# Transformer block with attention, gated recurrence, SwiGLU feed-forward and final scaling

A Trainium2 kernel in Tile, and a series of changes to it. Each change is traced through the code, then its result is given.

The kernel projects 1024 tokens of width 1024 into an attention branch and a gated recurrent branch, merges both through sigmoid gates, and follows with `w_out`, a feed-forward stage and later norms. In the projections and the feed-forward, each fp32 operand is split into a high and a low part, and three matmuls on `pe` rebuild the product; `act`, `dve` and `pool` split operands and combine results, while `nc.sync` moves data to and from DRAM tiles. The feed-forward uses seven products per unit instead of eight: `lefts` prepares weight factors in `ORDER`, `unit` consumes them through `next_left`, and `RIGHT` splits the activation factors out of `xs`, whose halves are updated in place. `Ring` objects hand out tags in turn from pools with `bufs=1`, so a tile gets its slot at its first write, once the earlier tile of that tag has been released. Tile derives the waits between engines from the recorded reads and writes.

## The inputs

The reference program's inputs, by name, type and shape:

~~~text
x: float32 [1, 1024, 1024]
p: float32 [1, 1, 1024, 256]
norm_mix: float32 [1, 1024]
w_in: float32 [1, 1024, 5632]
hg_lb: float32 [2, 512]
hg_norm: float32 [1, 128]
w_a_up: float32 [1, 512, 1024]
w_b_up: float32 [1, 512, 1024]
w_out: float32 [1, 1024, 1024]
norm_ffn: float32 [1, 1024]
w_gu: float32 [1, 1024, 5632]
w_down: float32 [1, 2816, 1024]
norm_ple: float32 [1, 1024]
w_pe: float32 [1, 256, 1024]
w_pg: float32 [1, 1024, 1024]
norm_final: float32 [1024]
~~~

## The kernel

This version passes the check below. Parts that the changes do not touch are left out, as marked.

~~~python
import math
from collections import deque
from contextlib import ExitStack
from itertools import chain, islice
import numpy as np
import concourse.bass as bass
import concourse.tile as tile
from concourse import mybir
from concourse._compat import with_exitstack
F32 = mybir.dt.float32
F32R = mybir.dt.float32r
U8 = mybir.dt.uint8
AF = mybir.ActivationFunctionType
ALU = mybir.AluOpType
PSUM = bass.MemoryType.PSUM
DRAM = bass.MemoryType.DRAM
P = 128
S = 1024
D = 1024
KD = D // P
NTOK = S // P
AW = 512
NPAIR = 4
HB = 4
FH = 2816
NF = FH // P
ORDER = (1, 5, 7, 2, 3, 4, 6)
DOWN_ORDER = (1, 5, 2, 6, 3, 7, 4)
NH = NF // 2
PARTS = ((0, 4), (4, 4), (8, 3))
WARM = 12
NSTART, NTOGETHER = 4, 3
LEAD, EVERY = (1, 1), (1, 2)
Y_ROW, Y_PV, Y_START = (0.4, 0.9), (0.6, 0.8), 0.5
SCALE_A, SCALE_B = 0.9, (1.6, 1.3, 1.3, 1.3, 1.0)
EPS = 1e-6
LEVELS = (1, 2, 4, 8, 16, 32, 64)
V_MIX, V_FFN, V_PLE, V_FIN, V_LB0, V_LB1, V_HGN = 0, 8, 16, 24, 32, 36, 40
NVEC = 41
class Ring:
    count = 0
    def __init__(self, pool, tags):
        self.pool, self.tags, self.n = pool, list(tags), 0
    def next(self, shape, dtype, name):
        tag = self.tags[self.n % len(self.tags)]
        self.n += 1
        Ring.count += 1
        return self.pool.tile(list(shape), dtype, tag=tag, name=f"{name}_{Ring.count}")
class Then:
    def __init__(self, first, n, rest):
        self.rings = [first] * n + [rest]
    def next(self, *args):
        return (self.rings.pop(0) if len(self.rings) > 1 else self.rings[0]).next(*args)
class Filler:
    def __init__(self):
        self.queue, self.credit = deque(), 0.0
    def add(self, gen):
        self.queue.append(gen)
        return gen
    def step(self):
        gen = self.queue[0]
        try:
            return next(gen)
        except StopIteration:
            self.queue.popleft()
            return 0.0
    def run(self, us):
        self.credit += us
        while self.queue and self.credit > 0:
            self.credit -= self.step()
        if not self.queue:
            self.credit = 0.0
    def finish(self, gen=None):
        while self.queue if gen is None else gen in self.queue:
            self.step()
    def along(self, steps, scale):
        for us in steps:
            self.run(us * scale)
def drain(gen):
    for _ in gen:
        pass
def beside(steps, prep):
    for us in steps:
        next(prep, None)
        yield us
    drain(prep)
@with_exitstack
def block_kernel(ctx: ExitStack, tc: tile.TileContext, a: dict, out: bass.AP):
    nc = tc.nc
    pe, dve, act, pool = nc.tensor, nc.vector, nc.scalar, nc.gpsimd
    cp = ctx.enter_context(tc.tile_pool(name="cp", bufs=1))
    sm = ctx.enter_context(tc.tile_pool(name="sm", bufs=8))
    sb = ctx.enter_context(tc.tile_pool(name="sb", bufs=1))
    ps = ctx.enter_context(tc.tile_pool(name="ps", bufs=1, space=PSUM))
    dr = ctx.enter_context(tc.tile_pool(name="dr", bufs=1, space=DRAM))
    def ring(ids):
        return Ring(sb, [f"s{i}" for i in ids])
    def half_ring(ids):
        return Ring(sb, [f"h{i}" for i in ids])
    def pring(*tags):
        return Ring(ps, tags)
    ident = cp.tile([P, P], F32, name="ident")
    ones = cp.tile([P, P], F32, name="ones")
    lmask = cp.tile([P, len(LEVELS), P // 2], U8, name="lmask")
    vec = cp.tile([P, NVEC], F32, name="vec")
    eps = cp.tile([P, 1], F32, name="eps")
    ones_r = cp.tile([P, P], F32R, name="ones_r")
# ... lines 108 to 110 left out
    def f32(t):
        return t.bitcast(F32)
    RAW, HI, LO = ring(range(0, 3)), ring(range(3, 6)), ring([8, 6, 7])
    def weight(src, shape, hi_ring=None, lo_ring=None):
        raw = RAW.next(shape, F32, "wr")
        nc.sync.dma_start(raw, src)
        hi = (hi_ring or HI).next(shape, F32R, "wh")
        lo = (lo_ring or LO).next(shape, F32R, "wl")
        pool.tensor_scalar(hi, raw, 1.0, 0.0, ALU.mult, ALU.add)
        dve.tensor_sub(lo, raw, f32(hi))
        return hi, lo
    def weight_parts(src, shape):
        raw, hi, lo = RAW.next(shape, F32, "wr"), HI.next(shape, F32R, "wh"), LO.next(shape, F32R, "wl")
        def part(j):
            ks = slice(4 * j, 4 * j + 4)
            nc.sync.dma_start(raw[:, ks], src[:, ks])
            pool.tensor_scalar(hi[:, ks], raw[:, ks], 1.0, 0.0, ALU.mult, ALU.add)
            dve.tensor_sub(lo[:, ks], raw[:, ks], f32(hi)[:, ks])
        return (hi, lo), part
    def gemm_steps(dst, w, x, c0, n, ks, first=True, last=True):
        hi, lo = w
        for k in ks:
            xh, xl = x[k]
            pe.matmul(dst, hi[:, k, :], xh[:, c0 : c0 + n], start=first and k == ks[0], stop=False)
            pe.matmul(dst, hi[:, k, :], xl[:, c0 : c0 + n], start=False, stop=False)
            pe.matmul(dst, lo[:, k, :], xh[:, c0 : c0 + n], start=False, stop=last and k == ks[-1])
            yield 3 * 0.214 * n / 512
    def gemm(*args, **kw):
        drain(gemm_steps(*args, **kw))
    def newton(y, acc, tmp):
        dve.tensor_mul(tmp, y, y)
        dve.scalar_tensor_tensor(tmp, tmp, -0.5, acc, op0=ALU.mult, op1=ALU.mult)
        return dve.scalar_tensor_tensor(y, tmp, 1.5, y, op0=ALU.add, op1=ALU.mult)
    def rstd_rep(dst, sq, bank, inv, t1, t2, first=True):
        pe.matmul(bank, ones, sq, start=first, stop=True)
        act.activation(dst, bank, AF.Abs_reciprocal_sqrt, bias=eps, scale=inv)
        read = act.activation(t1, bank, AF.Identity, bias=eps, scale=inv)
        return read, newton(dst, t1, t2)
    def split(src, hr, lr):
        h, l = hr.next([P, S], F32R, "h"), lr.next([P, S], F32R, "l")
        act.copy(h, src)
        dve.tensor_sub(l, src, f32(h))
        return h, l
    def split_gain(src, gcol, hi, lo):
        act.activation(hi, src, AF.Identity, scale=vec[:, gcol : gcol + 1])
        dve.scalar_tensor_tensor(lo, src, vec[:, gcol : gcol + 1], f32(hi), op0=ALU.mult, op1=ALU.subtract)
    halves = c0, c1 = slice(0, 512), slice(512, 1024)
    def block(slots, src, eng=dve):
        t = slots.next([P, 2, 512], F32R, "B")
        act.copy(t[:, 0], src)
        eng.tensor_sub(t[:, 1], src, f32(t)[:, 0])
        return t[:, 0], t[:, 1]
    def right_b11(f, i, n, slots):
        return block(slots, f[i][:, c0])
    def right_t1(f, i, n, slots, eng=dve):
        dve.tensor_sub(f[i][:, c0], f[i][:, c1], f[i][:, c0])
        return block(slots, f[i][:, c0], eng)
    def right_t3(f, i, n, slots, eng=dve):
        pool.tensor_sub(f[i][:, c1], f[i + n][:, c1], f[i][:, c1])
        return block(slots, f[i][:, c1], eng)
    def right_b21(f, i, n, slots):
        return block(slots, f[i + n][:, c0])
    def right_b22(f, i, n, slots):
        return block(slots, f[i + n][:, c1])
    def right_t4(f, i, n, slots, t2=None, eng=dve):
        if t2 is None:
            t2 = f[i + n][:, c1]
            pool.tensor_sub(t2, t2, f[i][:, c0])
        dve.tensor_sub(f[i + n][:, c0], f[i + n][:, c0], t2)
        return block(slots, f[i + n][:, c0], eng)
    def right_t2(f, i, n, slots, t2=None, eng=dve):
        return block(slots, f[i + n][:, c1] if t2 is None else t2, eng)
    RIGHT = {1: right_b11, 5: right_t1, 7: right_t3, 2: right_b21, 3: right_b22, 4: right_t4, 6: right_t2}
    def product_part(dst, q, right, more, first, last):
        for k, (bh, bl) in enumerate(right):
            end = last and k == len(right) - 1
            pe.matmul(dst, q[:, 0, k], bh, start=first and not more and k == 0, stop=False, skip_group_check=more)
            pe.matmul(dst, q[:, 0, k], bl, start=False, stop=False, skip_group_check=more)
            pe.matmul(dst, q[:, 1, k], bh, start=False, stop=end, skip_group_check=more)
    def winograd(units, qr, sr, after=()):
        def lefts():
            for src0, src1, n in units:
                w0, w1 = RAW.next([P, 2 * n, P], F32, "w0"), RAW.next([P, 2 * n, P], F32, "w1")
                nc.sync.dma_start(w0, src0)
                nc.sync.dma_start(w1, src1)
                a11, a12, a21, a22 = w0[:, :n], w0[:, n:], w1[:, :n], w1[:, n:]
                s12, s34 = sr.next([P, 2, n, P], F32, "s12"), sr.next([P, 2, n, P], F32, "s34")
                s1, s2, s3, s4 = s12[:, 0], s12[:, 1], s34[:, 0], s34[:, 1]
                pool.tensor_add(s1, a21, a22)
                pool.tensor_sub(s3, a11, a21)
                pool.tensor_sub(s2, s1, a11)
                pool.tensor_sub(s4, a12, s2)
                left = {1: a11, 2: a12, 3: s4, 4: a22, 5: s1, 6: s2, 7: s3}
                for m in ORDER:
                    q = qr.next([P, 2, n, P], F32R, "q")
                    act.copy(q[:, 0], left[m])
                    dve.tensor_sub(q[:, 1], left[m], f32(q)[:, 0])
                    yield q
        left_gen, ahead, unit_gen = chain(lefts(), after), [], iter(enumerate(units))
        banks = (pring("b0", "b1", "b2", "ov"), pring("pt0", "pt1", "sp"))
        def lead():
            ahead.extend(islice(left_gen, len(qr.tags) - len(ahead)))
        def next_left():
            lead()
            return ahead.pop(0)
        def product(dst, n, right, more):
            product_part(dst, next_left(), right[:n], more, True, True)
        def unit(right, tr):
            i, (_, _, n) = next(unit_gen)
            if i % 2 == 0:
                b1, b2, b3, b4 = (banks[0].next([P, 512], F32, "u") for _ in range(4))
            else:
                b1, b2 = (banks[1].next([P, 512], F32, "u") for _ in range(2))
                b34 = banks[1].next([P, 2, 512], F32, "u")
                b3, b4 = b34[:, 0], b34[:, 1]
            m, v = tr.next([P, 2, 512], F32, "m"), tr.next([P, 2, 512], F32, "v")
            bank = {1: b1, 2: b1, 3: b4, 4: b3, 5: b4, 6: b2, 7: b3}
            kept = {1: m[:, 0], 5: m[:, 1]}
            m57, u = v[:, 0], v[:, 1]
            for j in ORDER:
                product(bank[j], n, right[j], j in (2, 3, 4))
                if j in kept:
                    act.copy(kept[j], bank[j])
                if j == 7:
                    dve.tensor_add(m57, b3, kept[5])
                if j == 6:
                    dve.tensor_add(u, b2, kept[1])
                yield j, {2: b1, 3: b4, 4: b3, 7: m57, 6: u}.get(j)
        return unit, next_left, lead
    H = ring(range(9, 25))
    SQ = ring([47])
    MS = pring("pt0")
    TMP = ring([37, 38])
    EV = half_ring([0, 1, 2])
    sg_dram = dr.tile([16, P, S], F32, name="sg_dram")
    def gate_row(j):
        return (j % 2) * 8 + j // 2
    XR, SQT = ring(range(25, 33)), ring([39, 40])
# ... lines 249 to 251 left out
    scratch = cp.tile([P, 1], F32, name="scratch")
    act.activation(scratch, eps, AF.Square)
    warm = MS.next([P, 512], F32, "warm")
    for _ in range(WARM):
        pe.matmul(warm[:, :P], ones, ones, start=True, stop=True)
    w_start = [weight_parts(a["w_in"][20 + t], [P, KD, P]) for t in range(NTOGETHER)]
    both = ps.tile([P, 2, 512], F32, tag="sp", name="start")
    banks = [ps.tile([P, 512], F32, tag=t, name=f"start_{t}") for t in ("b0", "b1", "b2", "ov")]
    banks = [banks[:2], banks[2:], [both[:, 0], both[:, 1]]]
    TB = {5: (33, 34, 35, 36), 7: (41, 42, 43, 44), 4: (25, 26, 27, 45), 6: (32, 29, 30, 48)}
    right = {j: [None] * 4 for j in TB}
    def start_rights(j, i):
        for k in {5: (i,), 7: (i + 4,)}.get(j, ()):
            act.activation(xr8[k], xr8[k], AF.Identity, scale=vec[:, V_MIX + k : V_MIX + k + 1])
        right[j][i] = RIGHT[j](xr8, i, 4, ring([TB[j][i]]))
    def latest(engine):
        return next(i for i in reversed(nc.cur_bb.bb.instructions) if i.engine == engine)
    for k in range(KD):
        xr = XR.next([P, S], F32, "xr")
        h, l = H.next([P, S], F32R, "xh"), H.next([P, S], F32R, "xl")
        for c, cs in enumerate(halves if k == 0 else [slice(0, S)]):
            nc.sync.dma_start(xr[:, cs], a["xT"][k][:, cs])
            if k == 0:
# ... lines 275 to 279 left out
            split_gain(xr[:, cs], V_MIX + k, h[:, cs], l[:, cs])
        xg.append((h, l))
        xr8.append(xr)
        if k == 0:
            w_start[2][1](0)
# ... lines 285 to 292 left out
        for ((hi, lo), _), bs in zip(w_start, banks):
            for b, cs in zip(bs, halves):
                pe.matmul(b, hi[:, k, :], h[:, cs], start=k == 0, stop=False)
                pe.matmul(b, hi[:, k, :], l[:, cs], start=False, stop=False)
                pe.matmul(b, lo[:, k, :], h[:, cs], start=False, stop=k == KD - 1)
        if k == 6:
            nc.sync.dma_start(ident, a["ident"])
# ... lines 300 to 302 left out
    rs = ring([46]).next([P, S], F32, "rs")
    t1, t2 = TMP.next([P, S], F32, "t"), TMP.next([P, S], F32, "t")
    for c in range(2):
        cs = slice(c * 512, c * 512 + 512)
        scale_read, _ = rstd_rep(rs[:, cs], sqs[:, cs], MS.next([P, 512], F32, "ms"), 1.0 / D, t1[:, cs], t2[:, cs])
    with tc.issue_after(last_sum.ins):
        w_next = weight(a["w_in"][20 + NTOGETHER], [P, KD, P], ring([45]), ring([48]))
        last_split = latest(last_sum.ins.engine)
    with tc.issue_after(last_split), tc.issue_after(last_square.ins):
        for i in range(4):
            start_rights(5, i)
    banks.append([ps.tile([P, 512], F32, tag=t, name=f"start_{t}") for t in ("pt1", "pt0")])
    for b, cs in zip(banks[-1], halves):
        gemm(b, w_next, xg, cs.start, 512, range(KD))
    GT = ring([37, 38, 39])
    for t, bs in enumerate(banks):
        ev = GT.next([P, S], F32, "gt")
        for c, cs in enumerate(halves):
            emptied = dve.tensor_mul(ev[:, cs], bs[c], rs[:, cs])
            first_emptied = emptied if t < 2 else first_emptied
        nc.sync.dma_start(sg_dram[gate_row(t)], ev)
    MM = pring("b0", "b1", "b2", "sp", "ov")
    QK, VR, PT = ring(range(25, 34)), ring([39, 37, 38, 40, 36, 2, 5, 7]), ring([45, 48])
    PR = (ring([34, 35]), ring(range(41, 45)))
    OT = half_ring([3])
    ya_dram = dr.tile([NPAIR, P, S], F32, name="ya_dram")
    yb_dram = dr.tile([HB, P, S], F32, name="yb_dram")
    qk_dram = dr.tile([2 * NPAIR, P, S], F32, name="qk_dram")
    hg_dram = {n: dr.tile([HB, P, S], F32, name=f"hg{n}_dram") for n in "fkqg"}
    def proj_chunk(dst, w, c):
        cs = slice(c * 512, c * 512 + 512)
        b = MM.next([P, 512], F32, "mm")
        yield from gemm_steps(b, w, xg, c * 512, 512, range(KD))
        dve.tensor_mul(dst, b, rs[:, cs])
    def qk_parts(p, h, res):
        q, kh, kl = res[p, h] = [QK.next([P, S], F32R, name) for name in ("q", "kh", "kl")]
        both, rows = (slice(0, 64), slice(64, 128)), slice(64 * h, 64 * h + 64)
        for o in both:
            nc.sync.dma_start(f32(kl)[o], qk_dram[2 * p + 1][rows])
        for cs in halves:
            raw = EV.next([P, 512], F32, "qr")
            for o in both:
                nc.sync.dma_start(raw[o], qk_dram[2 * p][rows, cs])
            yield
            act.copy(q[:, cs], raw)
            act.copy(kh[:, cs], f32(kl)[:, cs])
            yield
            dve.tensor_sub(q[64:, cs], raw[64:], f32(q)[64:, cs])
            dve.tensor_sub(kl[:, cs], f32(kl)[:, cs], f32(kh)[:, cs])
            yield
    def nat_gemm(b, wts, t):
        ts_ = slice(t * P, (t + 1) * P)
        for k in range(KD):
            hi, lo = wts[k // 4]
            xh, xl = xg[k]
            pe.matmul(b, xh[:, ts_], hi[:, k % 4, :], start=(k == 0), stop=False)
            pe.matmul(b, xh[:, ts_], lo[:, k % 4, :], start=False, stop=False)
            pe.matmul(b, xl[:, ts_], hi[:, k % 4, :], start=False, stop=(k == KD - 1))
            yield 3 * 0.107
    def v_gemm(half, vs):
        wts = [weight(a["w_v"][half, j], [P, 4, 256]) for j in range(2)]
        for t in range(NTOK):
            if t % 2 == 0:
                vs.append(VR.next([P, 2, 4, 2, 64], F32R, "v"))
            v = vs[-1]
            b = MM.next([P, 512], F32, "mm")[:, :256]
# ... lines 369 to 374 left out
            )
    def gate_gemm(j, w=None):
        w = w or weight(a["w_in"][20 + j], [P, KD, P])
        for c in range(2):
            ev = EV.next([P, 512], F32, "gt")
            yield from proj_chunk(ev, w, c)
            nc.sync.dma_start(sg_dram[gate_row(j)][:, c * 512 : c * 512 + 512], ev)
    SEG = {1: (256,), 2: (256,), 3: (384,), 4: (512,), 5: (512, 256), 6: (512, 256), 7: (512, 384), 8: (512, 512)}
    def attend_rows(g, qkh, rows):
        q, kh, kl = qkh
        pr2 = None
        for i in range(4 * g, 4 * g + 4):
            n = (i + 1) * P
            sp = ps.tile([P, S], F32, tag="sp", name=f"sp{Ring.count}")
            k0 = 0
            for w in SEG[i + 1]:
                ks = slice(k0, k0 + w)
                pe.matmul(sp[:, ks], q[:, i * P : i * P + P], kh[:, ks], start=True, stop=False)
                pe.matmul(sp[:, ks], q[:, i * P : i * P + P], kl[:, ks], start=False, stop=True)
                k0 += w
            if g:
                pr = PR[1].next([P, S], F32, "p")
            elif i % 2 == 0:
                pr2 = PR[0].next([P, 2, 512], F32, "p")
                pr = pr2[:, 0]
            else:
                pr = pr2[:, 1]
            m = sm.tile([P, 1], F32, tag="m", name="m")
            den = sm.tile([P, 1], F32, tag="den", name="den")
            rd = sm.tile([P, 1], F32, tag="rd", name="rd")
# ... lines 405 to 413 left out
    def attend_values(p, h, g, rows, vs):
        hh = (2 * p + h) % 4
        s_, o_ = slice(64 * h, 64 * h + 64), slice(64 - 64 * h, 128 - 64 * h)
        ov = ps.tile([P, 512], F32, tag="ov", name=f"ov{p}{h}{g}")
        nj = 4 * g + 4
        def pv(j, c0, pth):
            lv = vs[j // 2][:, j % 2, hh].rearrange("p a d -> p (a d)")
            pe.matmul(ov[:, c0:], lv, pth[:, 0, c0:], start=(j == 0), stop=False)
            pe.matmul(ov[:, c0:], lv, pth[:, 1, c0:], start=False, stop=(j == nj - 1))
        behind = None
        for j in range(nj):
            i0 = max(0, j - 4 * g)
            pt = ps.tile([P, 512], F32, tag=f"pt{j % 2}", name=f"pt{p}{h}{g}{j}")
# ... lines 427 to 442 left out
    def together(values, rows, lead, every):
        yield from islice(rows, lead)
        for n, us in enumerate(values):
            yield us
            if n % every == every - 1:
                yield from islice(rows, 1)
        yield from rows
    HP = pring("sp", "pt0", "pt1", "ov")
    VN = ring([39, 37, 38, 40])
    FR, QR, GR, KR = ring([25, 29]), ring([26, 30]), ring([27, 28]), ring([33, 34])
    GS, AR = ring([31, 32]), ring([41, 7])
    QD, KN, ST = ring([42, 43]), ring([44]), ring([45])
    N1, N2, N3 = ring([48]), ring([47]), ring([36])
    def ib_gemm(half, vn):
        wts = [weight(a["w_ib"][half, j], [P, 4, 256]) for j in range(2)]
        vn += [VN.next([P, 4, 256], F32, "vn") for _ in range(2)]
        for t in range(NTOK):
            b = MM.next([P, 512], F32, "mm")[:, :256]
            yield from nat_gemm(b, wts, t)
            act.activation(vn[t // 4][:, t % 4, :], b, AF.Identity, scale=rn[:, t : t + 1])
    def hg_parts(hd):
        res = {n: r.next([P, S], F32, n) for n, r in (("f", FR), ("k", KR), ("q", QR), ("g", GR))}
        for n, t in res.items():
            nc.sync.dma_start(t, hg_dram[n][hd])
        return res
# ... lines 468 to 482 left out
    def double(hl, res):
        view = lambda t: t.rearrange("p (n two h) -> p n two h", two=2, h=hl)
        whole = res["whole"][hl].rearrange("p (n two) -> p n two", two=2)
        kv, qv = view(res["k"]), view(res["qd"])
        eng = pool if hl == LEVELS[-1] else dve
        for t, half in ((kv, 0), (qv, 1)):
            by = whole[:, :, 1 - half : 2 - half]
            eng.tensor_mul(t[:, :, half, :], t[:, :, half, :], by if hl == 1 else by.to_broadcast([P, S // (2 * hl), hl]))
# ... lines 491 to 568 left out
    lb, oml = cp.tile([P, HB], F32, name="lb"), cp.tile([P, HB], F32, name="oml")
    e0, e1 = cp.tile([P, HB], F32, name="e0"), cp.tile([P, HB], F32, name="e1")
# ... lines 571 to 595 left out
    TG, EO = ring([37, 38, 39]), ring([40, 47, 8])
    def proj_dst(j):
        if j < 8:
            return qk_dram[j]
        return hg_dram["fg"[j % 2]][j // 2 - 4] if j < 16 else hg_dram["q"][j - 16]
    rn = cp.tile([P, NTOK], F32, name="rn")
# ... lines 602 to 632 left out
    MA, YA = ring(range(17, 25)), ring(range(9, 17))
    ya, ma = [], []
    def gates_a(d0):
        for d in range(d0, d0 + 4):
            ma.append(MA.next([P, S], F32, "ma"))
            nc.sync.dma_start(ma[d], sg_dram[d])
        for m in ma[d0:]:
            act.activation(m, m, AF.Sigmoid)
    def ya_parts():
        for j in range(NPAIR):
            yr = RAW.next([P, S], F32, "yr")
            nc.sync.dma_start(yr, ya_dram[j])
            ya.append(split(yr, YA, YA))
        yield 0.0
    def merge_a(d):
        w = weight(a["w_up"][d][:, :4], [P, 4, P])
        if d % 4 == 0:
            gates_a(d)
        m = ma[d]
        for c, cs in enumerate(halves):
            b = MM.next([P, 512], F32, "mm")
            yield from gemm_steps(b, w, ya, c * 512, 512, range(4))
            dve.tensor_mul(m[:, cs], b, m[:, cs])
    fill = Filler()
    gates = iter(range(NSTART, 16))
    def add_gates(n=None):
        for j in islice(gates, n):
            fill.add(gate_gemm(j))
# ... lines 661 to 663 left out
    MM = pring("b0", "b1", "b2")
    NB = ring([47]).next([P, S], F32, "nb")
    nc.sync.dma_start(NB, a["nb"])
    drain(v_gemm(0, vs[0]))
    RAW, HI, LO = ring([0, 1]), ring([3, 4]), ring([8, 6])
# ... lines 669 to 673 left out
    for (p, h, g), after in zip(groups, groups[1:] + [None]):
# ... lines 675 to 680 left out
        if p + 1 < NPAIR and g == 1:
            prep = qk_parts(p + 1, h, qk)
        if p == 3 and (h, g) == (1, 0):
            hg = [hg_parts(0)]
        if p == 3 and (h, g) == (1, 1):
            prep = hg_start(hg[0])
        next_rows, ahead = [], iter(())
        if after:
            p1, h1, g1 = after
            ahead = attend_rows(g1, qk[p1, h1], next_rows)
        values = attend_values(p, h, g, rows, vs[p // 2])
        fill.along(beside(together(values, ahead, LEAD[g], EVERY[g]), prep), SCALE_A)
        rows = next_rows
    fill.finish(ib_last)
    RAW, HI, LO = ring([0, 1, 2]), ring([3, 4, 5]), ring([8, 6])
    def overlapped(hd):
        front = chain(hg_start(hg[hd]) if hd else (), hg_scores(hg[hd])) if hd < HB else iter(())
        if hd:
            for us in hg_output(hd - 1, vn[(hd - 1) // 2], **hg[hd - 1]):
                yield us
                yield from islice(front, 1)
        if hd + 1 < HB:
            hg.append(hg_parts(hd + 1))
        yield from front
    add_gates()
# ... lines 706 to 713 left out
    MM = pring("b0", "b1", "b2", "sp", "pt0", "pt1", "ov")
    def mm():
        return MM.next([P, 512], F32, "mm")
    LO = ring([8, 6, 7])
    YB, SG, MH = ring([27, 33, 37, 39, 31, 32, 43, 44]), ring([35, 36, 34, 40]), ring(range(9, 25))
    yb, mx, later = [], [], []
    def split_half(src, hl, cs):
        act.copy(hl[0][:, cs], src[:, cs])
        dve.tensor_sub(hl[1][:, cs], src[:, cs], f32(hl[0])[:, cs])
    for j in range(HB):
        yr = RAW.next([P, S], F32, "yr")
        nc.sync.dma_start(yr, yb_dram[j])
        yb.append(split(yr, YB, YB))
    for d in range(KD):
        w = weight(a["w_up"][d][:, 4:], [P, 4, P])
        sb_ = SG.next([P, S], F32, "sb")
        nc.sync.dma_start(sb_, sg_dram[8 + d])
        act.activation(sb_, sb_, AF.Sigmoid)
        hl = MH.next([P, S], F32R, "h"), MH.next([P, S], F32R, "l")
        for cs in halves:
            b = mm()
            gemm(b, w, yb, cs.start, 512, range(4))
            dve.tensor_mul(sb_[:, cs], b, sb_[:, cs])
            (dve if d > 4 else pool).tensor_add(sb_[:, cs], sb_[:, cs], ma[d][:, cs])
            later.append((sb_, hl, cs))
            if len(later) > 1:
                split_half(*later.pop(0))
        mx.append(hl)
    split_half(*later.pop())
    x1_dram = dr.tile([KD, P, S], F32, name="x1_dram")
    act_dram = dr.tile([NF, P, S], F32, name="act_dram")
    def pair(r, name):
        return [r.next([P, 512], F32, name) for _ in range(2)]
    def square(d, c, x, sums, sq_ring, eng):
        if d == 0:
            act.activation(sums[c], x, AF.Square)
        else:
            sq = sq_ring.next([P, 512], F32, "sq")
            act.activation(sq, x, AF.Square)
            eng.tensor_add(sums[c], sums[c], sq)
    def token_scale(rs, sums, tmps):
        for c in range(2):
            rstd_rep(rs[c], sums[c], mm(), 1.0 / D, tmps[0], tmps[1])
    RS = dict(zip(ORDER, [list(range(j, j + 4)) for j in (35, 39, 43, 9, 13, 17, 21)]))
    SUMS, RS2 = half_ring([0, 1]), half_ring([2, 3])
    XS, XG = ring([25, 26]), ring(range(27, 35))
    SLOTS = {j: ring(r) for j, r in RS.items()}
    sums = pair(SUMS, "sums")
    xs, right = [None] * KD, {j: [] for j in ORDER}
    for d in (0, 4, 1, 5, 2, 6, 3, 7):
        x = XS.next([P, S], F32, "x1")
        nc.sync.dma_start(x, a["xT"][d])
        w = weight(a["w_out"][d], [P, KD, P])
        bs = [mm(), mm()]
        if d == 0:
            for b, cs in zip(bs, halves):
                gemm(b, w, mx, cs.start, 512, range(KD - 1), last=False)
        for b, cs in zip(bs, halves):
            gemm(b, w, mx, cs.start, 512, range(KD - 1 if d == 0 else 0, KD), first=d > 0)
            dve.tensor_add(x[:, cs], b, x[:, cs])
        nc.sync.dma_start(x1_dram[d], x)
        g = XG.next([P, S], F32, "xg")
        xs[d] = g
        for c, cs in enumerate(halves):
            act.activation(g[:, cs], x[:, cs], AF.Identity, scale=vec[:, V_FFN + d : V_FFN + d + 1])
        for j in ORDER[:2] if d < 4 else ORDER[2:3]:
            right[j].append(RIGHT[j](xs, d % 4, 4, SLOTS[j]))
        if d >= 4:
            f = xs[d - 4]
            pool.tensor_sub(f[:, c0], g[:, c1], f[:, c0])
        for c, cs in enumerate(halves):
            square(d, c, x[:, cs], sums, RS2, pool)
    for j in ORDER[3:]:
        t2 = [(xs[i][:, c0],) if j in (4, 6) else () for i in range(4)]
        right[j] = [RIGHT[j](xs, i, 4, SLOTS[j], *t2[i]) for i in range(4)]
    first_dram = dr.tile([NH, P, 2, 512], F32, name="first_dram")
    second_dram = dr.tile([NH, P, 2, 512], F32, name="second_dram")
    t_dram = {j: dr.tile([NH, P, 512], F32, name=f"t{j}_dram") for j in (5, 7, 4, 6)}
    down_src = {1: first_dram[:, :, 0], 2: second_dram[:, :, 0], 3: second_dram[:, :, 1]}
    down_src.update({j: t for j, t in t_dram.items()})
    S_SLOTS = [ring([i]) for i in range(16, 22)]
    def down_lefts():
        need = {1: ((0, 0),), 5: ((1, 0), (1, 1)), 2: ((0, 1),), 6: ((0, 0),), 3: ((0, 1),), 7: ((0, 0), (1, 0)), 4: ((1, 1),)}
        sums = {}
        for j in DOWN_ORDER:
            for d in range(4):
                for p, (k0, n) in enumerate(PARTS):
                    raw = RAW.next([P, 2, n, P], F32, "w")
                    for i, (row, half) in enumerate(need[j]):
                        nc.sync.dma_start(raw[:, i], a[f"w_dn{p}"][d + 4 * row, half])
                    x, src = raw[:, 0], raw[:, 0]
                    if j == 5:
                        if p == 0:
                            sums[d, 0] = S_SLOTS[d].next([P, 2, n, P], F32, "s")
                        if p == 2 and d % 2 == 0:
                            sums[d, 2] = S_SLOTS[4 + d // 2].next([P, 2, n, P], F32, "s")
                    if j in (5, 6, 3):
                        src = sums[d - d % 2, 2][:, d % 2] if p == 2 else sums[d, 0][:, p]
                        if j == 5:
                            dve.tensor_add(src, x, raw[:, 1])
                        elif j == 6:
                            dve.tensor_sub(src, src, x)
                        else:
                            dve.tensor_sub(src, x, src)
                    if j == 7:
                        dve.tensor_sub(src, x, raw[:, 1])
                    q = QR.next([P, 2, n, P], F32R, "q")
                    act.copy(q[:, 0], src)
                    dve.tensor_sub(q[:, 1], src, f32(q)[:, 0])
                    yield q
    T, QR = ring([29, 30, 31, 34, 8]), ring(range(3, 8))
    ffn_unit, next_left, _ = winograd(
        [(a["w_gu"][2 * ft], a["w_gu"][2 * ft + 1], 4) for ft in range(NF)], QR, ring([47, 48]), down_lefts()
    )
    BT, TT, TH = ring([25, 26]), ring([27]), half_ring([0, 1])
    DOWN_SLOTS = ring([28, 32, 33] + RS[1] + RS[5]), ring(RS[7] + RS[2] + RS[3][:3])
    STAGE = ring([26, 27])
    def down_rights(n, right):
        for i0 in range(0, NH, 2):
            m = min(2, NH - i0)
            t = STAGE.next([P, 2, 512], F32, "st")
            nc.sync.dma_start(t[:, :m], down_src[DOWN_ORDER[n]][i0 : i0 + m].rearrange("i p t -> p i t"))
            for i in range(m):
                right.append(block(DOWN_SLOTS[n % 2], t[:, i]))
                yield
    rs, down_right = None, {n: [] for n in range(len(DOWN_ORDER))}
    for ft in range(NF):
        done = {}
        if ft == NF - 1:
            ahead = down_rights(0, down_right[0])
        for j, r in ffn_unit(right, T):
            done[j] = r
            if ft == NF - 1:
                for _ in islice(ahead, {1: 6, 5: 5}.get(j, 0)):
                    pass
            if j == 2 and rs is not None:
                gs = T.next([P, S], F32, "gs")
                dve.tensor_mul(gs[:, c0], r, rs[0])
                act.activation(gs[:, c0], gs[:, c0], AF.Silu)
        if rs is None:
            rs = pair(RS2, "rs")
            t = ring([33]).next([P, 2, 512], F32, "t")
            token_scale(rs, sums, [t[:, 0], t[:, 1]])
            gs = T.next([P, S], F32, "gs")
            dve.tensor_mul(gs[:, c0], done[2], rs[0])
            act.activation(gs[:, c0], gs[:, c0], AF.Silu)
        us = T.next([P, S], F32, "us")
        if ft >= NH:
            bt = BT.next([P, 2, 512], F32, "bt")
            nc.sync.dma_start(bt[:, 0], first_dram[ft - NH, :, 1])
            nc.sync.dma_start(bt[:, 1], t_dram[5][ft - NH])
        dve.tensor_add(gs[:, c1], done[3], done[6])
        dve.tensor_mul(gs[:, c1], gs[:, c1], rs[1])
        act.activation(gs[:, c1], gs[:, c1], AF.Silu)
        dve.tensor_add(us[:, c0], done[4], done[6])
        pool.tensor_add(us[:, c1], done[7], done[6])
        dve.tensor_mul(us[:, c0], us[:, c0], gs[:, c0])
        dve.tensor_mul(us[:, c1], us[:, c1], gs[:, c1])
        halves_of = us.rearrange("p (c t) -> p c t", c=2)
        if ft < NH:
            t1 = TH.next([P, 512], F32, "t1")
            nc.sync.dma_start(first_dram[ft], halves_of)
            dve.tensor_sub(t1, us[:, c1], us[:, c0])
            nc.sync.dma_start(t_dram[5][ft], t1)
        else:
            i = ft - NH
            nc.sync.dma_start(second_dram[i], halves_of)
            t23, t4 = TT.next([P, 2, 512], F32, "t23"), TH.next([P, 512], F32, "t4")
            dve.tensor_sub(t23[:, 0], us[:, c1], bt[:, 1])
            dve.tensor_sub(t4, us[:, c0], t23[:, 0])
            pool.tensor_sub(t23[:, 1], us[:, c1], bt[:, 0])
            nc.sync.dma_start(t_dram[6][i], t23[:, 0])
            nc.sync.dma_start(t_dram[4][i], t4)
            nc.sync.dma_start(t_dram[7][i], t23[:, 1])
    XA, KEEP, OUT = ring([29, 30, 31, 34, 16, 17, 18, 19]), [ring([22, 23]), ring([24, 25])], ring([8, 48])
    xa, sums, x3 = {}, pair(SUMS, "sums"), {}
    SQ2 = ring([47])
    X3 = ring(RS[7] + RS[2] + [13, 14, 15, 20, 21, 24, 25, 26])
    def bank_set(n):
        if n == 0:
            return [ps.tile([P, 512], F32, tag=t, name=f"dn{t}{Ring.count}") for t in ("b0", "b1", "b2", "ov")]
        two = ps.tile([P, 2, 512], F32, tag="sp", name=f"dnsp{Ring.count}")
        one = [ps.tile([P, 512], F32, tag=t, name=f"dn{t}{Ring.count}") for t in ("pt0", "pt1")]
        return [*one, two[:, 0], two[:, 1]]
    def kept_tiles(r, name):
        pairs = [r.next([P, 2, 512], F32, name) for _ in range(2)]
        return [pairs[d // 2][:, d % 2] for d in range(4)]
    def residual(i):
        xa[i] = XA.next([P, S], F32, "xa")
        nc.sync.dma_start(xa[i], x1_dram[i])
        return xa[i]
    def next_norm(i, c):
        if i not in x3:
            x3[i] = X3.next([P, S], F32R, "xh"), X3.next([P, S], F32R, "xl")
        x, cs = xa[i][:, halves[c]], halves[c]
        split_gain(x, V_PLE + i, x3[i][0][:, cs], x3[i][1][:, cs])
        square(i, c, x, sums, SQ2, pool)
    def down_result(j, d, b):
        if j == 1:
            act.copy(u[d], b)
        if j == 5:
            act.copy(m57[d], b)
        if j == 2:
            t = OUT.next([P, 512], F32, "t")
# ... lines 918 to 922 left out
        if j == 3:
            t = OUT.next([P, 512], F32, "t")
            dve.tensor_add(t, b, u[d])
            dve.tensor_mul(t, t, rs[1])
            dve.tensor_add(xa[d][:, c1], xa[d][:, c1], t)
        if j == 7:
            t, x = OUT.next([P, 512], F32, "t"), residual(d + 4)
            dve.tensor_add(m57[d], b, m57[d])
            dve.tensor_add(t, m57[d], u[d])
            dve.tensor_mul(t, t, rs[1])
            dve.tensor_add(x[:, c1], x[:, c1], t)
            dve.tensor_mul(u[d], u[d], rs[0])
            pool.tensor_add(x[:, c0], x[:, c0], u[d])
        if j == 4:
            t, x = OUT.next([P, 512], F32, "t"), xa[d + 4]
# ... lines 938 to 959 left out
    PX, PW = ring([41, 23, 47, 48]), ring([38, 42, 28, 7])
    WH, WL = ring([3, 4, 33, 35]), ring([5, 6, 36, 37])
# ... lines 962 to 1004 left out
    OS = ring([25, 26])
# ... lines 1006 to 1019 left out
        def scaled(d):
            x = xa[d][:, cs]
            (pool if d % 2 else dve).tensor_mul(x, x, rf[:, cs])
            nc.sync.dma_start(out[d][:, cs], x)
# ... lines 1024 to 1052 left out
def _tiles(w):
    k, n = w.shape
    return np.ascontiguousarray(w.reshape(k // P, P, n // P, P).transpose(2, 1, 0, 3))
def _strips(w):
    return np.ascontiguousarray(w.reshape(2, 4, P, 2, 256).transpose(3, 0, 2, 1, 4))
# ... lines 1058 to 1087 left out
def kernel(**inputs):
# ... lines 1089 to 1092 left out
    args = {
        k: nc.dram_tensor(k, v.shape, mybir.dt.from_np(v.dtype), kind="ExternalInput").ap() for k, v in arrays.items()
    }
    o = nc.dram_tensor("outT", (KD, P, S), F32, kind="ExternalOutput").ap()
# ... lines 1097 to 1102 left out
~~~

## The check

Each version is built for the chip and then run in the instruction-level simulator with its race detector on. The run must end, and the outputs must be finite and agree with the reference within bounds. A version can fail by a data race (a PSUM bank conflict among them), a semaphore race, a deadlock, NaN or inf, wrong values, a read of memory that it has not written, or a refusal by the build. The simulator fills memory that was never written with NaN and refuses most reads of bytes that still belong to an earlier tile. Tile gives a tile its slot at its first write; tiles of one tag take their slots in the order in which the code first writes them, while other ready work may be reordered; a deadlock over slots is found when the kernel is built.

## Change 1, to the kernel above

~~~diff
--- before.py
+++ after.py
@@ -187,12 +187,21 @@
             pe.matmul(dst, q[:, 0, k], bh, start=first and not more and k == 0, stop=False, skip_group_check=more)
             pe.matmul(dst, q[:, 0, k], bl, start=False, stop=False, skip_group_check=more)
             pe.matmul(dst, q[:, 1, k], bh, start=False, stop=end, skip_group_check=more)
-    def winograd(units, qr, sr, after=()):
+    def winograd(units, qr, sr, after=(), early=False):
         def lefts():
-            for src0, src1, n in units:
-                w0, w1 = RAW.next([P, 2 * n, P], F32, "w0"), RAW.next([P, 2 * n, P], F32, "w1")
-                nc.sync.dma_start(w0, src0)
-                nc.sync.dma_start(w1, src1)
+            def load(src, n, name):
+                w = RAW.next([P, 2 * n, P], F32, name)
+                nc.sync.dma_start(w, src)
+                return w
+            def split_left(x, n):
+                q = qr.next([P, 2, n, P], F32R, "q")
+                act.copy(q[:, 0], x)
+                dve.tensor_sub(q[:, 1], x, f32(q)[:, 0])
+                return q
+            second = None
+            for i, (src0, src1, n) in enumerate(units):
+                w0 = second if early and i == 1 else load(src0, n, "w0")
+                w1 = load(src1, n, "w1")
                 a11, a12, a21, a22 = w0[:, :n], w0[:, n:], w1[:, :n], w1[:, n:]
                 s12, s34 = sr.next([P, 2, n, P], F32, "s12"), sr.next([P, 2, n, P], F32, "s34")
                 s1, s2, s3, s4 = s12[:, 0], s12[:, 1], s34[:, 0], s34[:, 1]
@@ -201,11 +210,11 @@
                 pool.tensor_sub(s2, s1, a11)
                 pool.tensor_sub(s4, a12, s2)
                 left = {1: a11, 2: a12, 3: s4, 4: a22, 5: s1, 6: s2, 7: s3}
-                for m in ORDER:
-                    q = qr.next([P, 2, n, P], F32R, "q")
-                    act.copy(q[:, 0], left[m])
-                    dve.tensor_sub(q[:, 1], left[m], f32(q)[:, 0])
-                    yield q
+                for m in ORDER[1:] if early and i == 1 else ORDER:
+                    yield split_left(left[m], n)
+                    if early and i == 0 and m == ORDER[1]:
+                        second = load(units[1][0], n, "w0")
+                        yield split_left(second[:, :n], n)
         left_gen, ahead, unit_gen = chain(lefts(), after), [], iter(enumerate(units))
         banks = (pring("b0", "b1", "b2", "ov"), pring("pt0", "pt1", "sp"))
         def lead():
@@ -823,7 +832,7 @@
                     yield q
     T, QR = ring([29, 30, 31, 34, 8]), ring(range(3, 8))
     ffn_unit, next_left, _ = winograd(
-        [(a["w_gu"][2 * ft], a["w_gu"][2 * ft + 1], 4) for ft in range(NF)], QR, ring([47, 48]), down_lefts()
+        [(a["w_gu"][2 * ft], a["w_gu"][2 * ft + 1], 4) for ft in range(NF)], QR, ring([47, 48]), down_lefts(), early=True
     )
     BT, TT, TH = ring([25, 26]), ring([27]), half_ring([0, 1])
     DOWN_SLOTS = ring([28, 32, 33] + RS[1] + RS[5]), ring(RS[7] + RS[2] + RS[3][:3])
@@ -836,12 +845,15 @@
             for i in range(m):
                 right.append(block(DOWN_SLOTS[n % 2], t[:, i]))
                 yield
+    g0, g1 = ffn_unit(right, T), ffn_unit(right, T)
+    begun = [next(g0), next(g0)], [next(g1)]
+    first_units = [chain(begun[0], g0), chain(begun[1], g1)]
     rs, down_right = None, {n: [] for n in range(len(DOWN_ORDER))}
     for ft in range(NF):
         done = {}
         if ft == NF - 1:
             ahead = down_rights(0, down_right[0])
-        for j, r in ffn_unit(right, T):
+        for j, r in first_units.pop(0) if first_units else ffn_unit(right, T):
             done[j] = r
             if ft == NF - 1:
                 for _ in islice(ahead, {1: 6, 5: 5}.get(j, 0)):
~~~

The change makes `winograd` yield unit 1's first left right after unit 0's second, and issues those three products of two `ffn_unit` generators before the FFN loop, which then resumes them. Two things are to be checked: whether the banks `token_scale` takes from `mm()` can be freed before unit 1 needs `rs`, and whether `lefts` yields in the order the two generators call `next_left`.

`MM` is set to seven tags before the `w_up` loop. That loop calls `mm()` 8 × 2 = 16 times and the `w_out` loop 16 more; 32 mod 7 is 4, so `token_scale` takes `pt0` for `rs[0]` and `pt1` for `rs[1]`. Unit 1 is odd, so its `b1` is also a `pt0` tile, and `next(g1)` writes product 1 into it before the loop. Its last reader is `dve.tensor_mul(gs[:, c0], r, rs[0])`, at `j == 2` of unit 1.

With `bufs=1` the circle closes. The `mm()` tile needs unit 1's tile released; the release needs that multiply; the multiply needs `rs[0]`; `rs[0]` is computed from the `mm()` tile, which has no slot.

`lefts` yields 1 and 5 of unit 0, 1 of unit 1, then 7, 2, 3, 4, 6 of unit 0 and 5, 7, 2, 3, 4, 6 of unit 1. `begun` and the resumed generators pop in exactly that order, so the lefts match. The deadlock over `pt0` stops the build.

Verdict: it deadlocks.

Result: the version deadlocked.

~~~text
DeadlockException: Deadlock detected!
Tile w0_1055_8046 (needed by I-8047, InstDMACopy from kernel.py::194) is waiting for a slot of tag 's0' of pool 'sb' (bufs=1); all of that tag's slots are held by w1_1017_7769.
Tile mm_1009_7706 (needed by I-7707, InstMatmult from kernel.py::145) is waiting for a slot of tag 'pt0' of pool 'ps' (bufs=1); all of that tag's slots are held by u_992_7597.
Tile w1_1056_8048 (needed by I-8049, InstDMACopy from kernel.py::194) is waiting for a slot of tag 's1' of pool 'sb' (bufs=1); all of that tag's slots are held by w0_1036_7907.
Tile q_1033_7859 (needed by I-7860, InstTensorCopy from kernel.py::198) is waiting for a slot of tag 's6' of pool 'sb' (bufs=1); all of that tag's slots are held by q_1015_7751.
[cut]
~~~

## Change 2, to the kernel above

~~~diff
--- before.py
+++ after.py
@@ -187,12 +187,21 @@
             pe.matmul(dst, q[:, 0, k], bh, start=first and not more and k == 0, stop=False, skip_group_check=more)
             pe.matmul(dst, q[:, 0, k], bl, start=False, stop=False, skip_group_check=more)
             pe.matmul(dst, q[:, 1, k], bh, start=False, stop=end, skip_group_check=more)
-    def winograd(units, qr, sr, after=()):
+    def winograd(units, qr, sr, after=(), early=False):
         def lefts():
-            for src0, src1, n in units:
-                w0, w1 = RAW.next([P, 2 * n, P], F32, "w0"), RAW.next([P, 2 * n, P], F32, "w1")
-                nc.sync.dma_start(w0, src0)
-                nc.sync.dma_start(w1, src1)
+            def load(src, n, name):
+                w = RAW.next([P, 2 * n, P], F32, name)
+                nc.sync.dma_start(w, src)
+                return w
+            def split_left(x, n):
+                q = qr.next([P, 2, n, P], F32R, "q")
+                act.copy(q[:, 0], x)
+                dve.tensor_sub(q[:, 1], x, f32(q)[:, 0])
+                return q
+            second = None
+            for i, (src0, src1, n) in enumerate(units):
+                w0 = second if early and i == 1 else load(src0, n, "w0")
+                w1 = load(src1, n, "w1")
                 a11, a12, a21, a22 = w0[:, :n], w0[:, n:], w1[:, :n], w1[:, n:]
                 s12, s34 = sr.next([P, 2, n, P], F32, "s12"), sr.next([P, 2, n, P], F32, "s34")
                 s1, s2, s3, s4 = s12[:, 0], s12[:, 1], s34[:, 0], s34[:, 1]
@@ -201,11 +210,11 @@
                 pool.tensor_sub(s2, s1, a11)
                 pool.tensor_sub(s4, a12, s2)
                 left = {1: a11, 2: a12, 3: s4, 4: a22, 5: s1, 6: s2, 7: s3}
-                for m in ORDER:
-                    q = qr.next([P, 2, n, P], F32R, "q")
-                    act.copy(q[:, 0], left[m])
-                    dve.tensor_sub(q[:, 1], left[m], f32(q)[:, 0])
-                    yield q
+                for m in ORDER[1:] if early and i == 1 else ORDER:
+                    yield split_left(left[m], n)
+                    if early and i == 0 and m == ORDER[1]:
+                        second = load(units[1][0], n, "w0")
+                        yield split_left(second[:, :n], n)
         left_gen, ahead, unit_gen = chain(lefts(), after), [], iter(enumerate(units))
         banks = (pring("b0", "b1", "b2", "ov"), pring("pt0", "pt1", "sp"))
         def lead():
@@ -760,7 +769,7 @@
     SLOTS = {j: ring(r) for j, r in RS.items()}
     sums = pair(SUMS, "sums")
     xs, right = [None] * KD, {j: [] for j in ORDER}
-    for d in (0, 4, 1, 5, 2, 6, 3, 7):
+    for d in range(KD):
         x = XS.next([P, S], F32, "x1")
         nc.sync.dma_start(x, a["xT"][d])
         w = weight(a["w_out"][d], [P, KD, P])
@@ -776,14 +785,14 @@
         xs[d] = g
         for c, cs in enumerate(halves):
             act.activation(g[:, cs], x[:, cs], AF.Identity, scale=vec[:, V_FFN + d : V_FFN + d + 1])
-        for j in ORDER[:2] if d < 4 else ORDER[2:3]:
+        if d >= 4:
+            t2 = xs[d - 4][:, c0]
+            pool.tensor_sub(t2, g[:, c1], t2)
+        for j in (1, 5) if d < 4 else (7,):
             right[j].append(RIGHT[j](xs, d % 4, 4, SLOTS[j]))
-        if d >= 4:
-            f = xs[d - 4]
-            pool.tensor_sub(f[:, c0], g[:, c1], f[:, c0])
         for c, cs in enumerate(halves):
             square(d, c, x[:, cs], sums, RS2, pool)
-    for j in ORDER[3:]:
+    for j in (2, 3, 4, 6):
         t2 = [(xs[i][:, c0],) if j in (4, 6) else () for i in range(4)]
         right[j] = [RIGHT[j](xs, i, 4, SLOTS[j], *t2[i]) for i in range(4)]
     first_dram = dr.tile([NH, P, 2, 512], F32, name="first_dram")
@@ -823,7 +832,7 @@
                     yield q
     T, QR = ring([29, 30, 31, 34, 8]), ring(range(3, 8))
     ffn_unit, next_left, _ = winograd(
-        [(a["w_gu"][2 * ft], a["w_gu"][2 * ft + 1], 4) for ft in range(NF)], QR, ring([47, 48]), down_lefts()
+        [(a["w_gu"][2 * ft], a["w_gu"][2 * ft + 1], 4) for ft in range(NF)], QR, ring([47, 48]), down_lefts(), early=True
     )
     BT, TT, TH = ring([25, 26]), ring([27]), half_ring([0, 1])
     DOWN_SLOTS = ring([28, 32, 33] + RS[1] + RS[5]), ring(RS[7] + RS[2] + RS[3][:3])
~~~

The change adds an `early` order to `lefts`, turns it on for `ffn_unit`, runs the `w_out` loop in plain `d` order, and forms `t2` before the right factor of product 7. Two things are to be checked: whether each left that `next_left` pops belongs to the product consuming it, and whether the in-place updates of `xs` leave every right factor its intended operands.

With `early=True`, `lefts` yields unit 0's lefts 1 and 5, then unit 1's left 1 from `split_left(second[:, :n], n)`, then unit 0's 7, 2, 3, 4, 6. The FFN loop is still `for j, r in ffn_unit(right, T):`, so unit 0 calls `next_left` seven times in `ORDER` before unit 1 calls it once. Product 7 of unit 0 pops unit 1's left 1; products 2, 3, 4, 6 pop unit 0's lefts 7, 2, 3, 4; product 1 of unit 1 pops unit 0's left 6. Six products multiply the wrong weights. Every FFN left has shape `[P, 2, 4, P]`, so nothing refuses them. From product 5 of unit 1 the order agrees again.

The `xs` updates hold. `t2` changes only `c0` of `xs[d - 4]`, after `right_t1` made it; `right_t3` changes only `c1`. Products 2 and 3 then read the untouched `xs[i + 4]`, and `right_t4` overwrites its `c0` after product 2.

The wrong sums of units 0 and 1 reach `first_dram` and the down projection as finite, wrong values.

Verdict: it gives wrong values.

Result: the version gave wrong values.

~~~text
output 0 (1, 1024, 1024): relative error 5.434e-01 (under 2e-2 is asked for); farthest at (0, 543, 605): -0.5569247603416443 for 3.5140221118927
~~~

## Change 3, to the kernel above

~~~diff
--- before.py
+++ after.py
@@ -187,12 +187,21 @@
             pe.matmul(dst, q[:, 0, k], bh, start=first and not more and k == 0, stop=False, skip_group_check=more)
             pe.matmul(dst, q[:, 0, k], bl, start=False, stop=False, skip_group_check=more)
             pe.matmul(dst, q[:, 1, k], bh, start=False, stop=end, skip_group_check=more)
-    def winograd(units, qr, sr, after=()):
+    def winograd(units, qr, sr, after=(), early=False):
         def lefts():
-            for src0, src1, n in units:
-                w0, w1 = RAW.next([P, 2 * n, P], F32, "w0"), RAW.next([P, 2 * n, P], F32, "w1")
-                nc.sync.dma_start(w0, src0)
-                nc.sync.dma_start(w1, src1)
+            def load(src, n, name):
+                w = RAW.next([P, 2 * n, P], F32, name)
+                nc.sync.dma_start(w, src)
+                return w
+            def split_left(x, n):
+                q = qr.next([P, 2, n, P], F32R, "q")
+                act.copy(q[:, 0], x)
+                dve.tensor_sub(q[:, 1], x, f32(q)[:, 0])
+                return q
+            second = None
+            for i, (src0, src1, n) in enumerate(units):
+                w0 = second if early and i == 1 else load(src0, n, "w0")
+                w1 = load(src1, n, "w1")
                 a11, a12, a21, a22 = w0[:, :n], w0[:, n:], w1[:, :n], w1[:, n:]
                 s12, s34 = sr.next([P, 2, n, P], F32, "s12"), sr.next([P, 2, n, P], F32, "s34")
                 s1, s2, s3, s4 = s12[:, 0], s12[:, 1], s34[:, 0], s34[:, 1]
@@ -201,11 +210,11 @@
                 pool.tensor_sub(s2, s1, a11)
                 pool.tensor_sub(s4, a12, s2)
                 left = {1: a11, 2: a12, 3: s4, 4: a22, 5: s1, 6: s2, 7: s3}
-                for m in ORDER:
-                    q = qr.next([P, 2, n, P], F32R, "q")
-                    act.copy(q[:, 0], left[m])
-                    dve.tensor_sub(q[:, 1], left[m], f32(q)[:, 0])
-                    yield q
+                for m in ORDER[1:] if early and i == 1 else ORDER:
+                    yield split_left(left[m], n)
+                    if early and i == 0 and m == ORDER[1]:
+                        second = load(units[1][0], n, "w0")
+                        yield split_left(second[:, :n], n)
         left_gen, ahead, unit_gen = chain(lefts(), after), [], iter(enumerate(units))
         banks = (pring("b0", "b1", "b2", "ov"), pring("pt0", "pt1", "sp"))
         def lead():
@@ -760,7 +769,7 @@
     SLOTS = {j: ring(r) for j, r in RS.items()}
     sums = pair(SUMS, "sums")
     xs, right = [None] * KD, {j: [] for j in ORDER}
-    for d in (0, 4, 1, 5, 2, 6, 3, 7):
+    for d in range(KD):
         x = XS.next([P, S], F32, "x1")
         nc.sync.dma_start(x, a["xT"][d])
         w = weight(a["w_out"][d], [P, KD, P])
@@ -776,14 +785,14 @@
         xs[d] = g
         for c, cs in enumerate(halves):
             act.activation(g[:, cs], x[:, cs], AF.Identity, scale=vec[:, V_FFN + d : V_FFN + d + 1])
-        for j in ORDER[:2] if d < 4 else ORDER[2:3]:
+        if d >= 4:
+            t2 = xs[d - 4][:, c0]
+            pool.tensor_sub(t2, g[:, c1], t2)
+        for j in (1, 5) if d < 4 else (7,):
             right[j].append(RIGHT[j](xs, d % 4, 4, SLOTS[j]))
-        if d >= 4:
-            f = xs[d - 4]
-            pool.tensor_sub(f[:, c0], g[:, c1], f[:, c0])
         for c, cs in enumerate(halves):
             square(d, c, x[:, cs], sums, RS2, pool)
-    for j in ORDER[3:]:
+    for j in (2, 3, 4, 6):
         t2 = [(xs[i][:, c0],) if j in (4, 6) else () for i in range(4)]
         right[j] = [RIGHT[j](xs, i, 4, SLOTS[j], *t2[i]) for i in range(4)]
     first_dram = dr.tile([NH, P, 2, 512], F32, name="first_dram")
@@ -823,7 +832,7 @@
                     yield q
     T, QR = ring([29, 30, 31, 34, 8]), ring(range(3, 8))
     ffn_unit, next_left, _ = winograd(
-        [(a["w_gu"][2 * ft], a["w_gu"][2 * ft + 1], 4) for ft in range(NF)], QR, ring([47, 48]), down_lefts()
+        [(a["w_gu"][2 * ft], a["w_gu"][2 * ft + 1], 4) for ft in range(NF)], QR, ring([47, 48]), down_lefts(), early=True
     )
     BT, TT, TH = ring([25, 26]), ring([27]), half_ring([0, 1])
     DOWN_SLOTS = ring([28, 32, 33] + RS[1] + RS[5]), ring(RS[7] + RS[2] + RS[3][:3])
@@ -836,12 +845,15 @@
             for i in range(m):
                 right.append(block(DOWN_SLOTS[n % 2], t[:, i]))
                 yield
+    g0, g1 = ffn_unit(right, T), ffn_unit(right, T)
+    begun = [next(g0), next(g0)], [next(g1)]
+    first_units = [chain(begun[0], g0), chain(begun[1], g1)]
     rs, down_right = None, {n: [] for n in range(len(DOWN_ORDER))}
     for ft in range(NF):
         done = {}
         if ft == NF - 1:
             ahead = down_rights(0, down_right[0])
-        for j, r in ffn_unit(right, T):
+        for j, r in first_units.pop(0) if first_units else ffn_unit(right, T):
             done[j] = r
             if ft == NF - 1:
                 for _ in islice(ahead, {1: 6, 5: 5}.get(j, 0)):
@@ -853,7 +865,9 @@
         if rs is None:
             rs = pair(RS2, "rs")
             t = ring([33]).next([P, 2, 512], F32, "t")
-            token_scale(rs, sums, [t[:, 0], t[:, 1]])
+            for c in range(2):
+                bank = ps.tile([P, 512], F32, tag="b1", name=f"ms{c}")
+                rstd_rep(rs[c], sums[c], bank, 1.0 / D, t[:, 0], t[:, 1])
             gs = T.next([P, S], F32, "gs")
             dve.tensor_mul(gs[:, c0], done[2], rs[0])
             act.activation(gs[:, c0], gs[:, c0], AF.Silu)
~~~

The change starts three products of the first two FFN units before the loop, reorders `lefts` and the `w_out` loop accordingly, and computes `rs` through tiles of tag `b1`. Two things are to be checked: whether tag `b1` is free for both `rstd_rep` calls while unit 1 is open, and whether the lefts from `lefts` match the products of `g0` and `g1` in order.

Unit 0 is even, so its banks are `b0`, `b1`, `b2`, `ov`, and its variable `b2` is the tile of tag `b1`. Only product 6 writes that tile, and only `dve.tensor_add(u, b2, kept[1])` reads it; neither needs `rs`. After that add, `ms0` takes the slot. Two `act.activation` reads in `rstd_rep` release it, and `ms1` follows the same way. Unit 1 sits on `pt0`, `pt1` and `sp`, and the `rs[0]` that its multiply needs comes through tag `b1`, not through those banks. Unit 2 writes the tag next, after unit 1 in the code. No wait returns to its origin.

`lefts` yields eight factors for unit 0's pass: 1, 5, unit 1's 1, then 7, 2, 3, 4, 6. It then yields six for unit 1: 5, 7, 2, 3, 4, 6. `begun` pops two for `g0` and one for `g1`; at `ft == 0` `g0` pops five, and at `ft == 1` `g1` pops six. The replayed pairs in `chain` only store `None` in `done`. Each product gets its own left, and `down_lefts` starts after 154.

Verdict: it passes the check.

Result: the version passed the check.

## Change 4, on top of change 3

~~~diff
--- before.py
+++ after.py
@@ -788,13 +788,11 @@
         if d >= 4:
             t2 = xs[d - 4][:, c0]
             pool.tensor_sub(t2, g[:, c1], t2)
-        for j in (1, 5) if d < 4 else (7,):
-            right[j].append(RIGHT[j](xs, d % 4, 4, SLOTS[j]))
+        for j in (1, 5) if d < 4 else (7, 2, 3, 6, 4):
+            sums_there = (t2,) if j in (4, 6) else ()
+            right[j].append(RIGHT[j](xs, d % 4, 4, SLOTS[j], *sums_there))
         for c, cs in enumerate(halves):
-            square(d, c, x[:, cs], sums, RS2, pool)
-    for j in (2, 3, 4, 6):
-        t2 = [(xs[i][:, c0],) if j in (4, 6) else () for i in range(4)]
-        right[j] = [RIGHT[j](xs, i, 4, SLOTS[j], *t2[i]) for i in range(4)]
+            square(d, c, x[:, cs], sums, RS2, dve)
     first_dram = dr.tile([NH, P, 2, 512], F32, name="first_dram")
     second_dram = dr.tile([NH, P, 2, 512], F32, name="second_dram")
     t_dram = {j: dr.tile([NH, P, 512], F32, name=f"t{j}_dram") for j in (5, 7, 4, 6)}
~~~

The change builds the right factors of products 2, 3, 6 and 4 inside the `w_out` loop for `d >= 4`, and moves the square sums from `pool` to `dve`. Two things are to be checked: whether slots `s9` to `s24` can pass from `mx` to these factors while later `w_out` products still read `mx`, and whether `right_t4` overwrites its `xs` half only after its other readers.

`MH` puts `mx[k]` on slots 9 + 2k and 10 + 2k, and the gemms of every `d` read all eight pairs. `RS` gives products 2, 3, 4 and 6 the slots 9–12, 13–16, 17–20 and 21–24. A factor first written at `d == 4` therefore waits until the gemms of `d == 7` have read `mx`. Those gemms need weights and `mm()` banks, and the adds after them need `x` on `s25` or `s26`. The banks are released by `dve.tensor_add(x[:, cs], b, x[:, cs])`; `x` is released by its gain, its squares and its DMA. None of these reads a late factor, and the `dve` square sums touch only `sums` and `sq`. Other ready work may pass the waiting blocks, so the slots change hands without a circle.

For each `d >= 4` the tuple runs 7, 2, 3, 6, 4. Product 2 reads `c0` of `xs[d]` in both instructions of `block`; products 7 and 3 read only its `c1`; product 6 reads `t2` in `xs[d - 4]`. `right_t4`, given `t2`, then overwrites `c0` of `xs[d]`, and Tile orders that write behind product 2's reads.

Verdict: it passes the check.

Result: the version passed the check.

## Change 5, to the kernel above

~~~diff
--- before.py
+++ after.py
@@ -324,9 +324,10 @@
     MM = pring("b0", "b1", "b2", "sp", "ov")
     QK, VR, PT = ring(range(25, 34)), ring([39, 37, 38, 40, 36, 2, 5, 7]), ring([45, 48])
     PR = (ring([34, 35]), ring(range(41, 45)))
-    OT = half_ring([3])
+    EV, OT = half_ring([0, 1, 2]), half_ring([3])
     ya_dram = dr.tile([NPAIR, P, S], F32, name="ya_dram")
     yb_dram = dr.tile([HB, P, S], F32, name="yb_dram")
+    sg_dram = dr.tile([16, P, S], F32, name="sg_dram")
     qk_dram = dr.tile([2 * NPAIR, P, S], F32, name="qk_dram")
     hg_dram = {n: dr.tile([HB, P, S], F32, name=f"hg{n}_dram") for n in "fkqg"}
     def proj_chunk(dst, w, c):
~~~

The change creates a new `EV` ring and a new `sg_dram` tile under the existing names, after the starting gates have been stored. Two things are to be checked: whether every row that `gates_a` and the `SG` loads read from `sg_dram` was written to that same tile, and whether the new `EV` ring shares tags `h0` to `h2` safely with any other tiles there.

`banks` holds four entries when the starting loop runs `nc.sync.dma_start(sg_dram[gate_row(t)], ev)`. `gate_row` maps t = 0, 1, 2, 3 to rows 0, 8, 1, 9, all stored in the first `sg_dram`. The new line then binds the name to a second tile; `dr.tile` allocates and copies nothing. `gate_gemm` stores into that second tile, and its `j` come from `gates = iter(range(NSTART, 16))`, so 4 to 15: rows 2–7 and 10–15. `gates_a(0)` starts with `nc.sync.dma_start(ma[d], sg_dram[d])` at d = 0. Row 0 of the second tile has had no write, so the whole `[P, S]` row reads as NaN. Row 1 is in the same state, and so are rows 8 and 9 for the `SG` loads.

The `EV` ring is harmless. A `Ring` holds only a pool, tag names and a counter; the slot belongs to tag `h0`, `h1` or `h2` in pool `sb`. A first write there waits for the previous tile's release whichever object named the tag. The fault is the unwritten gate rows.

Verdict: it produces NaN or inf.

Result: the version produced NaN or inf.

~~~text
NonfiniteError: sg_dram_460 has 131072 nan elements, 100%
~~~

## Change 6, on top of change 3

~~~diff
--- before.py
+++ after.py
@@ -769,7 +769,7 @@
     SLOTS = {j: ring(r) for j, r in RS.items()}
     sums = pair(SUMS, "sums")
     xs, right = [None] * KD, {j: [] for j in ORDER}
-    for d in range(KD):
+    for d in (0, 4, 1, 5, 2, 6, 3, 7):
         x = XS.next([P, S], F32, "x1")
         nc.sync.dma_start(x, a["xT"][d])
         w = weight(a["w_out"][d], [P, KD, P])
@@ -785,14 +785,14 @@
         xs[d] = g
         for c, cs in enumerate(halves):
             act.activation(g[:, cs], x[:, cs], AF.Identity, scale=vec[:, V_FFN + d : V_FFN + d + 1])
+        for j in ORDER[:2] if d < 4 else ORDER[2:3]:
+            right[j].append(RIGHT[j](xs, d % 4, 4, SLOTS[j]))
         if d >= 4:
-            t2 = xs[d - 4][:, c0]
-            pool.tensor_sub(t2, g[:, c1], t2)
-        for j in (1, 5) if d < 4 else (7,):
-            right[j].append(RIGHT[j](xs, d % 4, 4, SLOTS[j]))
+            f = xs[d - 4]
+            pool.tensor_sub(f[:, c0], g[:, c1], f[:, c0])
         for c, cs in enumerate(halves):
             square(d, c, x[:, cs], sums, RS2, pool)
-    for j in (2, 3, 4, 6):
+    for j in ORDER[3:]:
         t2 = [(xs[i][:, c0],) if j in (4, 6) else () for i in range(4)]
         right[j] = [RIGHT[j](xs, i, 4, SLOTS[j], *t2[i]) for i in range(4)]
     first_dram = dr.tile([NH, P, 2, 512], F32, name="first_dram")
~~~

The change returns the `w_out` loop to the interleaved order of `d`, forms product 7's right factor before the in-place `t2` subtraction, and keeps the early FFN start. Two things are to be checked: whether `right_t1`, `right_t3` and the `t2` subtraction each read `xs` halves holding the intended values, and whether the `XG` slots are released before the early units' `T` tiles need them.

For `d < 4`, product 1 copies `c0` of `xs[d]`, B11, before `right_t1` replaces it with B12 − B11. The partner `d + 4` comes next. `right_t3` writes only `c1` of `xs[d]`, as B22 − B12, and reads `c1` of the partner. The subtraction through `f` writes only `c0`, as B22 − (B12 − B11), behind product 5's reads of that half. Neither changes the partner, so both orders of the two give the same operands. After the loop, products 2 and 3 read B21 and B22, and only then does `right_t4` overwrite B21.

`XG` is called in the order of `d`, so `s29`, `s30`, `s31` and `s34` hold `xs[1]`, `xs[5]`, `xs[2]` and `xs[7]`. `T` gives the first pair to unit 0's `m` and `v` and the second to unit 1's. The last readers are blocks of products 6 and 4, written to slots 17–24, which `mx` leaves after the gemms of `d == 7`. None of these blocks reads an FFN result, so all four slots are released and the early units proceed.

Verdict: it passes the check.

Result: the version passed the check.
